# A change to a kernel

A Trainium2 kernel in raw Bass. Each change is traced through the code before it is run; then its result is given, and at the end why.

## The inputs

From the reference program:

~~~python
D_MODEL = 1024
BATCH = 1
SEQ = 512
DEPTH = 2
DEC_BATCH = 8
DEC_SEQ = 8
PAST_LEN = 256
PAGE_SIZE = 128
N_HEADS_A = 8
HEAD_DIM_A = 64
WIDTH_A = N_HEADS_A * HEAD_DIM_A
Q_BLOCK = 128
WIDTH_B = 512
N_BLOCKS_B = 8
BLOCK_B = WIDTH_B // N_BLOCKS_B
CONV_B = 4
LRU_C = 8.0
WIDTH_C = 512
CONV_C = 3
N_BRANCH = 3
FFN_HIDDEN = 2816
RMS_EPS = 1e-6
IN_SIZES = (WIDTH_A, WIDTH_A, WIDTH_A, N_HEADS_A, WIDTH_B, WIDTH_B, WIDTH_C, WIDTH_C, WIDTH_C, N_BRANCH * D_MODEL)
N_IN = 3 * WIDTH_A + N_HEADS_A + 2 * WIDTH_B + 3 * WIDTH_C + N_BRANCH * D_MODEL
N_MIX = WIDTH_A + WIDTH_B + WIDTH_C
kernel_name = 'fox_rglru_shortconv_macaron_step'
~~~

The reference program's inputs, by name, type and shape:

~~~text
x_prompt: float32 [1, 512, 1024]
x_sample: float32 [8, 8, 1024]
cache_k: float32 [20, 2, 128, 8, 64]
cache_v: float32 [20, 2, 128, 8, 64]
cache_logf: float32 [20, 2, 128, 8]
state_lru_h: float32 [8, 2, 512]
state_lru_conv: float32 [8, 2, 3, 512]
state_sc_conv: float32 [8, 2, 2, 512]
page_table: int32 [8, 2]
ffn1_norm: float32 [2, 1024]
ffn1_w_in: float32 [2, 1024, 5632]
ffn1_w_out: float32 [2, 2816, 1024]
mix_norm: float32 [2, 1024]
w_in: float32 [2, 1024, 7176]
b_forget: float32 [2, 8]
q_norm: float32 [2, 64]
k_norm: float32 [2, 64]
lru_conv_w: float32 [2, 4, 512]
lru_conv_b: float32 [2, 512]
lru_wa: float32 [2, 8, 64, 64]
lru_ba: float32 [2, 512]
lru_wx: float32 [2, 8, 64, 64]
lru_bx: float32 [2, 512]
lru_lambda: float32 [2, 512]
sc_conv_w: float32 [2, 3, 512]
w_branch: float32 [2, 1536, 1024]
w_out: float32 [2, 1024, 1024]
ffn2_norm: float32 [2, 1024]
ffn2_w_in: float32 [2, 1024, 5632]
ffn2_w_out: float32 [2, 2816, 1024]
~~~

## The kernel

This version passes the check below. Parts that the changes do not touch are left out, as marked.

~~~python
from contextlib import ExitStack
import concourse.bass as bass
import numpy as np
from concourse import mybir
F32 = mybir.dt.float32
F32R = mybir.dt.float32r
BF16 = mybir.dt.bfloat16
I32 = mybir.dt.int32
ALU = mybir.AluOpType
ACT = mybir.ActivationFunctionType
AX = mybir.AxisListType
P = 128
D = 1024
KD = D // P
DEPTH = 2
SEQ = 512
QB = SEQ // P
SB, ST = 8, 8
NS = SB * ST
N = SEQ + NS
HF = N // 2
H, HD = 8, 64
PAIRS = H // 2
# ... lines 24 to 26 left out
PAGE = 128
NPG = 2
PAST = NPG * PAGE
N_IN = 3 * WID + H + 2 * WID + 3 * WID + 3 * D
COL_Q, COL_K, COL_V, COL_F = 0, WID, 2 * WID, 3 * WID
# ... lines 32 to 37 left out
XB, XCW = UB - HB_, UC - HC_
SB0, SC0 = HB_ + SEQ, HC_ + SEQ
R_CW, R_CB, R_BA, R_BX, R_LAM, R_SW, R_H0, R_CS, R_SS, NR = 0, 4, 5, 6, 7, 8, 11, 19, 43, 59
O_HP, O_CP, O_SP, O_HS, O_CS, O_SS, NO = 0, 1, 4, 6, 14, 38, 54
# ... lines 42 to 56 left out
    def slot(self, k):
        return (self.first_tile + k) % 4
    def turn(self, k, layer, step=0):
        whole = self.plan["layer_tiles"] // 4
        return layer * whole + step * (self.tiles // 4) + (self.plan["before"] + self.first_tile + k) // 4
# ... lines 62 to 92 left out
def build(nc, t_in, t_out):
    S, plan = make_plan()
    with ExitStack() as ctx:
        ctx.enter_context(nc.allow_non_contiguous_dma(reason="one value per partition: forget biases"))
        def sem(name):
            return ctx.enter_context(nc.semaphore(name))
        def sb(name, shape, dt=F32, where=ctx):
            return where.enter_context(nc.sbuf_tensor(name, shape, dt))
        ps = [ctx.enter_context(nc.psum_tensor(f"ps{i}", [P, 2, 512], F32)) for i in range(4)]
        x = sb("x", [P, KD, N])
        hh = sb("hh", [P, KD, N], F32R)
        hl = sb("hl", [P, KD, N], F32R)
# ... lines 105 to 108 left out
        identb = sb("identb", [P, P], BF16)
        maskd = sb("maskd", [P, P], BF16)
# ... lines 111 to 125 left out
        small = sb("small", [P, 64])
        tmp = [sb(f"tmp{i}", [P, UB + 1]) for i in range(7)]
        ident = const[:, C_ID:C_ID + P]
# ... lines 129 to 136 left out
            rowsg = sb("rowsg", [26, DEPTH, P], F32, m)
            cmask = sb("cmask", [P, 2 * P], F32, m)
            spt = [sb(f"spt{i}", [P, DEPTH, 4], F32, m) for i in range(5)]
        with ExitStack() as m:
            yout = sb("yout", [P, 5, D], F32, m)
        with ExitStack() as m:
            o = sb("o", [P, 12, N], F32, m)
            with ExitStack() as m2:
# ... lines 145 to 151 stand in the diff
                kp = sb("kp", [P, N], F32, m2)
                cp = sb("cp", [96, SEQ], BF16, m2)
                ck = sb("ck", [96, SEQ], BF16, m2)
                cq = [sb(f"cq{i}", [96, SEQ], BF16, m2) for i in range(2)]
                rhss = sb("rhss", [P, 3 * P], F32, m2)
                lhss = sb("lhss", [P, P], F32, m2)
                qeo = [sb(f"qeo{i}", [P, P], F32, m2) for i in range(2)]
                cs = sb("cs", [P, PAST + ST], F32, m2)
                lfp = sb("lfp", [P, NPG, 2 * NS], F32, m2)
                lf = sb("lf", [F_W, N], F32, m2)
                vp = sb("vp", [P, 5, P], F32, m2)
                vtok = sb("vtok", [P, 5, WID], F32, m2)
                kout = sb("kout", [P, 5, P], F32, m2)
                lfo = sb("lfo", [P, 5, H], F32, m2)
# ... lines 166 to 181 left out
        x_loaded = sem("x_loaded")
        in_loaded, pages_loaded = sem("in_loaded"), sem("pages_loaded")
        unit_loaded = [sem(f"unit_loaded{i}") for i in range(2)]
        hi_ready, lo_ready = sem("hi_ready"), sem("lo_ready")
        filled = [sem(f"filled{i}") for i in range(4)]
        freed = [sem(f"freed{i}") for i in range(4)]
        consts_ready = sem("consts_ready")
        pre_done = sem("pre_done")
        sq_ready, sq_added = sem("sq_ready"), sem("sq_added")
        rstd_ready, hh_ready, h_ready = sem("rstd_ready"), sem("hh_ready"), sem("h_ready")
        by_ready, gelu_ready, gate_ready = sem("by_ready"), sem("gelu_ready"), sem("gate_ready")
        silu_ready, a_ready = sem("silu_ready"), sem("a_ready")
        wf_loaded, wf_hi, wf_ready = sem("wf_loaded"), sem("wf_hi"), sem("wf_ready")
# ... lines 195 to 205 stand in the diff
        m_ready = sem("m_ready")
        y_stored = sem("y_stored")
        def wait_apart(eng, what, value):
            if not isinstance(value, int):
                value = eng.snap(value)
                eng.compute_val(value)
            eng.wait_ge(pre_done, 1)
            eng.wait_ge(what, value)
        def cols(k):
            return ps[k][:, :, 0:HF]
        def chunk(buf, at):
# ... lines 217 to 222 stand in the diff
            if rowwise:
                return wraw[:, u, j * 4 * P:(j + 1) * 4 * P].rearrange("p (k c) -> p k c", c=P)
            return wraw[:, u, :].rearrange("p (k c) -> p k c", c=256)[:, :, j * P:(j + 1) * P]
        def split_tile(buf, j, rowwise=False):
            n = 4 if rowwise else KD
            return buf[:, j, 0:n * P].rearrange("p (k c) -> p k c", c=P)
        def ahead(st, k):
            k2 = k + 2
            rowwise = st is S["pair"] and k2 in (6, 7)
# ... lines 232 to 234 left out
        def _(sp):
# ... lines 236 to 240 left out
            for n, name in enumerate(("q_norm", "k_norm")):
                for e in range(2):
                    sp.dma_start(rowsg[24 + n:25 + n, :, HD * e:HD * (e + 1)], t_in[name].rearrange("(a l) d -> a l d", a=1)).then_inc(in_loaded, 16)
# ... lines 244 to 255 left out
            def load(st, k, L, i, *parts):
# ... lines 257 to 260 left out
                for name, k0, kc, c0, nc_ in parts:
                    src = t_in[name].rearrange("l (k p) n -> l p k n", p=P)[bass.ds(L, 1), :, k0:k0 + kc, bass.ds(c0, nc_)]
# ... lines 263 to 279 left out
            def past_forgets(L):
                norm = S["ffn1norm"]
                wait_apart(sp, filled[norm.slot(0)], norm.turn(0, L) + 1)
                sp.wait_ge(pages_loaded, 16)
                for s in range(SB):
                    for g in range(NPG):
                        page = sp.value_load(pages[0:1, s * NPG + g:s * NPG + g + 1], min_val=0, max_val=t_in["cache_k"].shape[0] - 1)
                        src = t_in["cache_logf"][bass.ds(page, 1), bass.ds(L, 1), :, :].rearrange("a b t h -> (a b t) h")
                        sp.dma_start(lfp[:, g, s * H:(s + 1) * H], src).then_inc(lfp_loaded, 16)
            with sp.Fori(0, DEPTH) as L:
                sp.wait_ge(wf_ready, L + 1)
                for e in range(2):
                    src = t_in["w_in"].rearrange("l (k p) n -> l p k n", p=P)[bass.ds(L, 1), :, :, COL_F:COL_F + H]
                    sp.dma_start(wfr[:, :, H * e:H * (e + 1)], src.rearrange("l p k n -> p (l k) n")).then_inc(wf_loaded, 16)
                ffn("ffn1", L)
                fv = S["fv"]
                for k in range(2):
                    load(fv, k, L, 0, ("w_in", 0, KD, COL_V + 256 * k, 256))
                pr = S["pair"]
                with sp.Fori(0, PAIRS) as p:
                    def pages_of(name):
                        for s in range(SB):
                            for g in range(NPG):
                                page = sp.value_load(pages[0:1, s * NPG + g:s * NPG + g + 1], min_val=0, max_val=t_in["cache_k"].shape[0] - 1)
                                src = t_in[name].rearrange("a l t h d -> a l t (h d)")[bass.ds(page, 1), bass.ds(L, 1), :, bass.ds(p * P, P)]
                                sp.dma_start(kv[:, s * NPG + g, :], src.rearrange("a b t n -> (a b t) n")).then_inc(kv_loaded, 16)
# ... lines 306 to 312 stand in the diff
                            sp.dma_start(wab[HD * e:HD * (e + 1), j, HD * e:HD * (e + 1)], src).then_inc(wab_loaded, 16)
                    pages_of("cache_k")
                    load(pr, 3, L, p, ("w_in", 0, KD, p * P + COL_SB, P))
                    wait_apart(sp, filled[pr.slot(8)], pr.turn(8, L, p) + 1)
                    pages_of("cache_v")
                mg = S["merge"]
                with sp.Fori(0, mg.steps) as i:
# ... lines 320 to 322 left out
                with sp.Fori(0, 2) as i:
                    for k in range(2):
                        load(S["out"], k, L, i, ("w_out", 0, KD, i * 512 + 256 * k, 256))
                ffn("ffn2", L)
            sp.wait_ge(lo_ready, 2 * DEPTH * plan["layer_units"] - 2 + AHEAD)
            src = t_in["w_out"].rearrange("l (k p) n -> l p k n", p=P)[0, :, :, 0:256]
            sp.dma_start(wraw[:, 0, :].rearrange("p (k c) -> p k c", c=256), src).then_inc(unit_loaded[0], 32)
# ... lines 330 to 342 left out
        def _(pe):
            def wait_psum(st, k, L, i=0):
                pe.wait_ge(freed[st.slot(k)], st.turn(k, L, i))
# ... lines 346 to 357 left out
            def plain(st, k, w, chunks, rhs_hi, rhs_lo, L, i=0, before=None):
                wait_weights(st, w, L, i)
                wait_psum(st, k, L, i)
                project(st.slot(k), w, chunks, rhs_hi, rhs_lo, before=before).then_inc(filled[st.slot(k)], 1)
# ... lines 362 to 414 left out
            with pe.Fori(0, DEPTH) as L:
# ... lines 416 to 449 left out
                for g in range(NPG):
                    last = pe.transpose(ps[fv.slot(3)][:, 0, g * P:(g + 1) * P], lfp[:, g, :], ident)
                pe.wait_ge(rstd_ready, L + 1)
                for b in range(5):
                    tok = slice(b * P, b * P + P) if b < 4 else slice(N - P, N)
                    out = ps[fv.slot(3)][:, 1, b * P:(b + 1) * P] if b < 4 else ps[fv.slot(3)][:, 0, 2 * P:3 * P]
                    last = pe.transpose(out, tmp[6][:, tok], ident)
# ... lines 457 to 463 left out
                for b in range(5):
                    tok = slice(b * P, b * P + P) if b < 4 else slice(N - P, N)
                    last = pe.transpose(ps[fv.slot(7)][:, 0, b * H:(b + 1) * H], lf[0:H, tok], ident[0:H, 0:H])
                last.then_inc(filled[fv.slot(7)], 1)
                pr = S["pair"]
                with pe.Fori(0, PAIRS) as p:
                    it = L * PAIRS + p
                    plain(pr, 0, 0, range(KD), hh, hl, L, p)
                    plain(pr, 1, 1, range(KD), hh, hl, L, p)
                    plain(pr, 2, 2, range(KD), hh, hl, L, p)
                    for k in (3, 4):
                        pe.wait_ge(qk_squared, it * 2 + (k - 2))
                        wait_psum(pr, k, L, p)
                        for half in range(2):
                            last = pe.matmul(ps[pr.slot(k)][:, half, 0:HF], bones, tmp[k - 3][:, half * HF:half * HF + HF], start=True, stop=True)
                        last.then_inc(filled[pr.slot(k)], 1)
                    plain(pr, 5, 3, range(KD), hh, hl, L, p)
                    plain(pr, 6, 4, range(KD), hh, hl, L, p)
                    pe.wait_ge(kv_loaded, it * 512 + 256)
                    for k in (7, 8):
                        wait_psum(pr, k, L, p)
                        for g in range(8):
# ... lines 486 to 505 stand in the diff
                    out = ps[pr.slot(13)][:, 0, :]
                    pe.matmul(out[:, 0:3 * P], lhss[:], rhss[:], start=True, stop=False, skip_group_check=True)
                    pe.matmul(out[:, PAST:PAST + P], identb[:], masks[:], start=False, stop=False, skip_group_check=True)
                    for q in qeo:
# ... lines 510 to 522 stand in the diff
                        wait_psum(pr, k, L, p)
                        for half in range(2):
                            last = pe.matmul(ps[pr.slot(k)][:, half, 0:XB // 2], wab[:, k - 15, :],
                                             tmp[3][:, half * (XB // 2):(half + 1) * (XB // 2)], start=True, stop=True)
                        last.then_inc(filled[pr.slot(k)], 1)
                    offs = [0, P, 3 * P, 6 * P]
                    koffs = [0, 4 * P, 7 * P, 9 * P]
                    def transposed(e, k0):
                        pe.wait_ge(prob_ready, it * 3 + (e + 1))
                        for kb in range(QB):
                            k = k0 + kb // 2
                            if kb % 2 == 0:
                                wait_psum(pr, k, L, p)
                            for qb in range(kb, QB):
                                last = pe.transpose(ps[pr.slot(k)][:, kb % 2, (qb - kb) * P:(qb - kb + 1) * P],
# ... lines 538 to 551 stand in the diff
                    for c in range(3):
                        last = pe.transpose(ps[pr.slot(19)][:, 0, c * P:(c + 1) * P], probs[:, c * P:(c + 1) * P], ident)
                    last.then_inc(filled[pr.slot(19)], 1)
                    wait_weights(pr, 6, L, p)
                    wait_psum(pr, 20, L, p)
# ... lines 557 to 576 stand in the diff
                for t in range(4):
                    last = pe.transpose(ps[st.slot(0)][0:NO, 0, t * P:(t + 1) * P], fout[:, t, :], ident)
                last.then_inc(filled[st.slot(0)], 1)
                mg = S["merge"]
                with pe.Fori(0, mg.steps) as i:
                    for b in range(3):
                        for j in range(2):
                            plain(mg, 4 * b + j, 4 * b + j, range(KD), hh, hl, L, i)
                        pe.wait_ge(o_ready, L * 12 + 4 * (b + 1))
                        for j in range(2, 4):
                            plain(mg, 4 * b + j, 4 * b + j, range(4 * b, 4 * b + 4), oh, ol, L, i)
                with pe.Fori(0, 2) as i:
                    for k in range(4):
                        plain(S["out"], k, k, range(KD), mh, ml, L, i, before=(lambda c: pe.wait_ge(m_ready, L * 8 + (c + 1))) if k == 0 else None)
                ffn("ffn2", 2, L)
                for g in range(plan["tiles_used"], plan["layer_tiles"]):
                    pe.wait_ge(freed[g % 4], L * (plan["layer_tiles"] // 4) + (PRE_TILES + g) // 4)
                    pe.transpose(ps[g % 4][:, 0, 0:P], ident, ident).then_inc(filled[g % 4], 1)
            post = DEPTH * plan["layer_tiles"] + PRE_TILES
            last_st = S["ffn2"][-1][1]
            for k in range(4):
                pe.wait_ge(freed[last_st.slot(k)], last_st.turn(k, DEPTH - 1, 1) + 1)
            for b in range(5):
# ... lines 600 to 602 left out
                for c in range(KD):
                    last = pe.transpose(ps[g % 4][:, c // 4, (c % 4) * P:(c % 4 + 1) * P], x[:, c, tok], ident)
                last.then_inc(filled[g % 4], 1)
        @block.scalar
        def _(act):
            def wait_tile(st, k, L, i=0):
                act.wait_ge(filled[st.slot(k)], st.turn(k, L, i) + 1)
            def split_ahead(st, w, k, L, i=0, into=whi):
                if k is not None:
                    wait_tile(st, k, L, i)
                u, j, rowwise = ahead(st, w)
                base = st.first_unit + u
                slot = base % 2
                act.wait_ge(unit_loaded[slot], L * (plan["layer_units"] // 2 * 32) + i * (st.units // 2 * 32) + (base // 2 + 1) * 32)
                act.activation(split_tile(into, j, rowwise), raw_tile(slot, j, rowwise), ACT.Copy).then_inc(hi_ready, 1)
# ... lines 618 to 676 left out
            with act.Fori(0, DEPTH) as L:
# ... lines 678 to 693 left out
                for u in range(2):
                    k = (1, 4)[u]
                    wait_tile(fv, k, L)
                    for b in range(5):
                        if b == 4:
                            wait_tile(fv, k + 1, L)
                        ins = act.activation(vtok[:, b, u * 256:(u + 1) * 256],
# ... lines 701 to 708 left out
                with act.Fori(0, PAIRS) as p:
                    it = L * PAIRS + p
                    def free(k):
                        return freed[pr.slot(k)]
                    for k in (0, 1):
                        split_ahead(pr, k, k, L, p)
                        act.wait_ge(free(k), pr.turn(k, L, p) + 1)
                        act.activation(tmp[k][:, 0:N], (qp, kp)[k][:], ACT.Square).then_inc(qk_squared, 1)
                    split_ahead(pr, 2, 2, L, p)
                    for k in (3, 4):
                        wait_tile(pr, k, L, p)
                        act.activation(two(tmp[k - 3][:, 0:N]), cols(pr.slot(k)), ACT.Sqrt, bias=eps[:, 0:1]).then_inc(free(k), 1)
                    split_ahead(pr, 3, 5, L, p)
                    act.activation(two(chunk(o, p + 4)), cols(pr.slot(5)), ACT.Copy).then_inc(free(5), 1)
                    split_ahead(pr, 4, 6, L, p)
                    act.activation(two(tmp[5][:, 0:N]), cols(pr.slot(6)), ACT.Copy).then_inc(free(6), 1)
                    for k in (7, 8):
                        wait_tile(pr, k, L, p)
                        act.activation(kpt[:, (k - 7) * 1024:(k - 6) * 1024], ps[pr.slot(k)][:, :, :].rearrange("p b n -> p (b n)"), ACT.Copy)\
# ... lines 728 to 769 stand in the diff
                    act.activation(chunk(o, p + 4), chunk(o, p + 4), ACT.Gelu_apprx_tanh).then_inc(gelu_ready, 1)
                    act.wait_ge(root_in, it + 1)
# ... lines 772 to 788 stand in the diff
                wait_tile(st, 0, L)
                act.wait_ge(f_ready, L + 1)
                for c in range(12):
                    act.activation(oh[:, c, :], o[:, c, :], ACT.Copy).then_inc(oh_ready, 1)
                act.activation(frow[:, :], ps[st.slot(0)][0:NO, 0, :], ACT.Copy).then_inc(freed[st.slot(0)], 1)
                mg = S["merge"]
                with act.Fori(0, mg.steps) as i:
                    for b in range(3):
                        for j in range(4):
                            k = 4 * b + j
                            split_ahead(mg, k, k, L, i)
                            if j < 2:
                                act.wait_ge(freed[mg.slot(k)], mg.turn(k, L, i) + 1)
# ... lines 802 to 807 left out
                for g in range(plan["tiles_used"], plan["layer_tiles"]):
                    act.wait_ge(filled[g % 4], L * (plan["layer_tiles"] // 4) + (PRE_TILES + g) // 4 + 1)
                    act.activation(small[:, 60:61], ps[g % 4][:, 0, 0:1], ACT.Copy).then_inc(freed[g % 4], 1)
# ... lines 811 to 817 left out
        def _(dve):
            def wait_tile(st, k, L, i=0):
                dve.wait_ge(filled[st.slot(k)], st.turn(k, L, i) + 1)
            def split_ahead(st, w, L, i=0, hi=whi, lo=wlo):
                u, j, rowwise = ahead(st, w)
                slot = (st.first_unit + u) % 2
                dve.wait_ge(hi_ready, st.unit(0, L, i) * 2 + (w + 3))
                dve.tensor_tensor(split_tile(lo, j, rowwise), raw_tile(slot, j, rowwise), split_tile(hi, j, rowwise).bitcast(F32),
                                  ALU.subtract).then_inc(lo_ready, 1)
# ... lines 827 to 925 left out
            with dve.Fori(0, DEPTH) as L:
# ... lines 927 to 992 left out
                with dve.Fori(0, PAIRS) as p:
                    it = L * PAIRS + p
                    def free(k):
                        return freed[pr.slot(k)]
# ... lines 997 to 1012 left out
                    bx, norm = ps[pr.slot(2)], tmp[6]
# ... lines 1014 to 1027 left out
                    for par in range(2):
                        for e in range(2):
                            hs = slice(HD * e, HD * (e + 1))
                            dst = qeo[par][hs, :].rearrange("p (a b h q) -> p a b h q", b=2, h=2, q=ST)[:, :, par, e, :]
                            src = qp[hs, SEQ:N].rearrange("p (a b q) -> p a b q", b=2, q=ST)[:, :, par, :]
                            ins = dve.tensor_copy(dst, src)
                    ins.then_inc(qk_ready, 1)
                    def taps(out, u, n, w0, kw, bias):
                        if bias is None:
                            dve.tensor_scalar(out[:, 0:n], u[:, 0:n], prow[:, w0:w0 + 1], None, ALU.mult)
                        else:
                            dve.tensor_scalar(out[:, 0:n], u[:, 0:n], prow[:, w0:w0 + 1], prow[:, bias:bias + 1], ALU.mult, ALU.add)
                        for j in range(1, kw):
                            dve.drain()
                            ins = dve.scalar_tensor_tensor(out=out[:, 0:n], in0=u[:, j:j + n], scalar=prow[:, w0 + j:w0 + j + 1],
                                                           in1=out[:, 0:n], op0=ALU.mult, op1=ALU.add)
                        return ins
                    split_ahead(pr, 3, L, p)
# ... lines 1046 to 1103 stand in the diff
                    dve.tensor_tensor(oc[:, 0:HF], uc[:, 0:HF], sbp[:, 0, 0:HF], ALU.mult)
                    dve.tensor_tensor(oc[:, HF:SEQ], uc[:, HF:SEQ], sbp[:, 1, 0:SEQ - HF], ALU.mult)
                    ocs = o[:, bass.ds(p + 8, 1), SEQ:N].rearrange("p a (s t) -> p (a s) t", t=ST)
                    dve.tensor_tensor(ocs, sequences(uc, SC0, STEP_C, 0, ST), sbp[:, 1, SEQ - HF:HF].rearrange("p (s t) -> p s t", t=ST), ALU.mult).then_inc(free(20), 1)
                    split_ahead(pr, 6, L, p)
                    split_ahead(pr, 7, L, p)
                    dve.drain()
                    dve.wait_ge(root_ready, it + 1)
                    dve.tensor_tensor(I_[:, 0:XB], I_[:, 0:XB], T_[:, 0:XB], ALU.mult)
                    dve.tensor_tensor(small[:, 48:56], one_each(A, 0), prow[:, R_H0:R_H0 + SB], ALU.mult)
                    dve.drain()
                    dve.tensor_tensor(one_each(I_, 0), one_each(I_, 0), small[:, 48:56], ALU.add)
# ... lines 1116 to 1119 left out
                    dve.wait_ge(gelu_ready, it + 1)
# ... lines 1121 to 1168 left out
        def _(pool):
# ... lines 1170 to 1179 left out
            with pool.Fori(0, DEPTH) as L:
                add_squares(L * 24 + 8)
                fv, pr, st = S["fv"], S["pair"], S["state"]
                for k in (1, 2, 4, 5):
                    wait_apart(pool, freed[fv.slot(k)], fv.turn(k, L) + 1)
                dst = t_out["prompt_v"].rearrange("a l (b p) h d -> l p (a b) (h d)", p=P)[bass.ds(L, 1)]
                pool.dma_start(dst.rearrange("l p b n -> p (l b) n"), vtok[:, 0:4, :]).then_inc(v_stored, 16)
                dst = t_out["sample_v"].rearrange("s l t h d -> l s t (h d)")[bass.ds(L, 1)].rearrange("l s t n -> (l s) t n")
                pool.dma_start(dst, vtok[NS:P, 4, :]).then_inc(v_stored, 16)
                wait_apart(pool, freed[fv.slot(7)], fv.turn(7, L) + 1)
                dst = t_out["prompt_logf"].rearrange("a l (b p) h -> l p (a b) h", p=P)[bass.ds(L, 1)]
                pool.dma_start(dst.rearrange("l p b n -> p (l b) n"), lfo[:, 0:4, :]).then_inc(lf_stored, 16)
                dst = t_out["sample_logf"].rearrange("s l t h -> l s t h")[bass.ds(L, 1)].rearrange("l s t n -> (l s) t n")
                pool.dma_start(dst, lfo[NS:P, 4, :]).then_inc(lf_stored, 16)
# ... lines 1194 to 1200 stand in the diff
                    pool.dma_start(dst.rearrange("l s t n -> (l s) t n"), kout[NS:P, 4, :])\
                        .then_inc(k_stored, 16)
                wait_apart(pool, freed[st.slot(0)], st.turn(0, L) + 1)
                for name, r, n in (("prompt_lru_h", O_HP, 1), ("prompt_lru_conv", O_CP, HB_), ("prompt_sc_conv", O_SP, HC_),
                                   ("sample_lru_h", O_HS, SB), ("sample_lru_conv", O_CS, HB_), ("sample_sc_conv", O_SS, HC_)):
                    out = t_out[name]
                    if len(out.shape) == 3:
                        dst = out[:, bass.ds(L, 1), :].rearrange("s l n -> (s l) n")
                        pool.dma_start(dst, frow[r:r + n, :]).then_inc(f_stored, 16)
                    elif name.startswith("prompt"):
                        dst = out[:, bass.ds(L, 1), :, :].rearrange("s l r n -> (s l r) n")
                        pool.dma_start(dst, frow[r:r + n, :]).then_inc(f_stored, 16)
                    else:
                        dst = out[:, bass.ds(L, 1), :, :].rearrange("s l r n -> (s l) r n")
                        pool.dma_start(dst, frow[r:r + n * SB, :]).then_inc(f_stored, 16)
# ... lines 1216 to 1248 left out
def kernel(**inputs):
# ... lines 1250 to 1256 left out
    t_in = {name[3:]: nc.dram_tensor(name, a.shape, _mybir.dt.from_np(a.dtype), kind="ExternalInput").ap()
            for name, a in arrays.items()}
    t_out = {name: nc.dram_tensor(f"out_{name}", shape, _mybir.dt.float32, kind="ExternalOutput").ap()
# ... lines 1260 to 1263 left out
~~~

## The check

Each version is built for the chip and then run in the instruction-level simulator with its race detector on. The run must end, and the outputs must be finite and agree with the reference within bounds. A version can fail by a data race, a semaphore race, a deadlock, NaN or inf, wrong values, a read of memory that it has not written, or a refusal by the build. The simulator fills memory that was never written with NaN and refuses most reads of bytes that still belong to an earlier tile.

## Change 1, to the kernel above

~~~diff
--- before.py
+++ after.py
@@ -145,7 +145,7 @@
                 kv = sb("kv", [P, SB * NPG, P], F32, m2)
                 kpt = sb("kpt", [P, SB * PAST], F32, m2)
                 prob = [sb(f"prob{i}", [P, 10 * P], F32, m2) for i in range(2)]
-                probt = sb("probt", [P, 10 * P], F32, m2)
+                probt = [sb("probt", [P, 10 * P], F32, m2), kpt[:, 6 * P:16 * P]]
                 probs = sb("probs", [P, 3 * P], F32, m2)
                 probst = sb("probst", [P, 3 * P], F32, m2)
                 qp = sb("qp", [P, N], F32, m2)
@@ -195,11 +195,12 @@
         lfp_loaded, lfp_ready = sem("lfp_loaded"), sem("lfp_ready")
         absz_ready, expz_ready, logf_ready = sem("absz_ready"), sem("expz_ready"), sem("logf_ready")
         v_stored, k_stored, lf_stored, f_stored = sem("v_stored"), sem("k_stored"), sem("lf_stored"), sem("f_stored")
+        sample_pv, sample_rows = sem("sample_pv"), sem("sample_rows")
         kv_loaded, wab_loaded = sem("kv_loaded"), sem("wab_loaded")
         qk_squared, qk_ready = sem("qk_squared"), sem("qk_ready")
         xc_ready = sem("xc_ready")
         max_ready, exp_ready, prob_ready = sem("max_ready"), sem("exp_ready"), sem("prob_ready")
-        pv_done, vp_ready = sem("pv_done"), sem("vp_ready")
+        logits_ready, vp_ready = sem("logits_ready"), sem("vp_ready")
         gates_ready, root_in, root_ready = sem("gates_ready"), sem("root_in"), sem("root_ready")
         f_ready = sem("f_ready")
         oh_ready, o_ready = sem("oh_ready"), sem("o_ready")
@@ -217,6 +218,13 @@
             return buf[:, bass.ds(at, 1), :].rearrange("p a n -> p (a n)")
         def norm_gain(L, at):
             return gains[:, bass.ds(L, 1), bass.ds(at, 1)].rearrange("p l n -> p (l n)")
+        LOGIT_ORDER = ((0, 2, 3, 1), (1, 0, 2, 3))
+        def logits(e, qb):
+            pr = S["pair"]
+            if qb == 1:
+                return ps[pr.slot(10)][:, e, 0:2 * P]
+            own = ps[pr.slot((9, 11)[e])]
+            return own[:, 1, :] if qb == 3 else own[:, 0, 0:P] if qb == 0 else own[:, 0, P:4 * P]
         def two(ap):
             return ap.rearrange("p (b n) -> p b n", b=2)
         def raw_tile(u, j, rowwise=False):
@@ -306,7 +314,7 @@
                     load(pr, 0, L, p, ("w_in", 0, KD, p * P + COL_Q, P), ("w_in", 0, KD, p * P + COL_K, P))
                     load(pr, 1, L, p, ("w_in", 0, KD, p * P + COL_BX, P), ("w_in", 0, KD, p * P + COL_BY, P))
                     load(pr, 2, L, p, ("w_in", 0, KD, p * P + COL_SC, P), ("w_in", 0, KD, p * P + COL_SX, P))
-                    wait_apart(sp, filled[pr.slot(21)], pr.turn(21, L, p) - 5)
+                    wait_apart(sp, filled[pr.slot(23)], pr.turn(23, L, p) - 5)
                     for j, name in enumerate(("lru_wa", "lru_wx")):
                         for e in range(2):
                             src = t_in[name][bass.ds(L, 1), bass.ds(p * 2 + e, 1), :, :].rearrange("a b i j -> (a b i) j")
@@ -486,20 +494,25 @@
                             last = pe.transpose(ps[pr.slot(k)][:, g // 4, (g % 4) * P:(g % 4 + 1) * P], kv[:, (k - 7) * 8 + g, :], ident)
                         last.then_inc(filled[pr.slot(k)], 1)
                     pe.wait_ge(qk_ready, it + 1)
-                    for e in range(2):
-                        for qb in range(QB):
-                            k = 9 + 2 * e + qb // 2
-                            if qb % 2 == 0:
-                                wait_psum(pr, k, L, p)
-                            n = (qb + 1) * P
-                            out = ps[pr.slot(k)][:, qb % 2, :]
+                    for k in (9, 10, 11):
+                        wait_psum(pr, k, L, p)
+                    for qb in (0, 2, 1, 3):
+                        n = (qb + 1) * P
+                        qs = slice(qb * P, (qb + 1) * P)
+                        for e in range(2):
                             hs = slice(HD * e, HD * (e + 1))
-                            qs = slice(qb * P, (qb + 1) * P)
-                            pe.matmul(out[:, 0:n], qp[hs, qs], kp[hs, 0:n], start=True, stop=False)
-                            pe.matmul(out[:, 0:n], cq[e][:, qs], ck[:, 0:n], start=False, stop=False)
-                            last = pe.matmul(out[:, qb * P:n], identb[:], maskd[:], start=False, stop=True)
-                            if qb % 2:
-                                last.then_inc(filled[pr.slot(k)], 1)
+                            pe.matmul(logits(e, qb), qp[hs, qs], kp[hs, 0:n], start=True, stop=False, skip_group_check=True)
+                        for e in range(2):
+                            pe.matmul(logits(e, qb), cq[e][:, qs], ck[:, 0:n], start=False, stop=False, skip_group_check=True)
+                        for e in range(2):
+                            last = pe.matmul(logits(e, qb)[:, qb * P:n], identb[:], maskd[:], start=False, stop=True, skip_group_check=True)
+                            if qb == 3:
+                                last.then_inc(filled[pr.slot((9, 11)[e])], 1)
+                        if qb == 1:
+                            last.then_inc(filled[pr.slot(10)], 1)
+                        elif qb == 2:
+                            last.then_inc(logits_ready, 1)
+                    plain(pr, 12, 5, range(KD), hh, hl, L, p)
                     wait_psum(pr, 13, L, p)
                     for k in (7, 8):
                         pe.wait_ge(freed[pr.slot(k)], pr.turn(k, L, p) + 1)
@@ -510,13 +523,14 @@
                         pe.matmul(out[:, PAST:PAST + P], q[:], kp[:, N - P:N], start=False, stop=False, skip_group_check=True)
                     for s in range(SB):
                         quad = slice(32 * (s // 2), 32 * (s // 2) + 32)
-                        pe.matmul(out[quad, 0:PAST], qeo[s % 2][:, quad], kpt[:, s * PAST:(s + 1) * PAST],
-                                  start=False, stop=(s == SB - 1), skip_group_check=True, tile_position=(0, quad.start))
-                    pe.transpose(ps[pr.slot(13)][:, 0, 3 * P:4 * P], kp[:, N - P:N], ident)
+                        last = pe.matmul(out[quad, 0:PAST], qeo[s % 2][:, quad], kpt[:, s * PAST:(s + 1) * PAST],
+                                         start=False, stop=(s == SB - 1), skip_group_check=True, tile_position=(0, quad.start))
+                    last.then_inc(filled[pr.slot(13)], 1)
+                    wait_psum(pr, 14, L, p)
+                    pe.transpose(ps[pr.slot(14)][:, 0, 0:P], kp[:, N - P:N], ident)
                     for b in range(4):
-                        last = pe.transpose(ps[pr.slot(13)][:, 1, b * P:(b + 1) * P], kp[:, b * P:(b + 1) * P], ident)
-                    last.then_inc(filled[pr.slot(13)], 1)
-                    plain(pr, 14, 5, range(KD), hh, hl, L, p)
+                        last = pe.transpose(ps[pr.slot(14)][:, 1, b * P:(b + 1) * P], kp[:, b * P:(b + 1) * P], ident)
+                    last.then_inc(filled[pr.slot(14)], 1)
                     pe.wait_ge(xc_ready, it + 1)
                     pe.wait_ge(wab_loaded, it * 64 + 64)
                     for k in (15, 16):
@@ -538,14 +552,14 @@
                                                     prob[e][:, offs[qb] + kb * P:offs[qb] + (kb + 1) * P], ident)
                             if kb % 2:
                                 last.then_inc(filled[pr.slot(k)], 1)
-                    def weighted(e):
-                        k = (18, 23)[e]
-                        pe.wait_ge(freed[pr.slot(k)], pr.turn(k, L, p) + 1)
+                    def weighted():
+                        for k in (18, 22):
+                            pe.wait_ge(freed[pr.slot(k)], pr.turn(k, L, p) + 1)
                         for kb in range(QB):
-                            last = pe.matmul(ps[pr.slot(21)][HD * e:HD * (e + 1), 0, kb * P:SEQ], vp[:, kb, HD * e:HD * (e + 1)],
-                                             probt[:, koffs[kb]:koffs[kb] + (QB - kb) * P], start=(kb == 0), stop=(kb == QB - 1),
-                                             skip_group_check=True)
-                        return last
+                            for e in range(2):
+                                pe.matmul(ps[pr.slot(23)][HD * e:HD * (e + 1), 0, kb * P:SEQ], vp[:, kb, HD * e:HD * (e + 1)],
+                                          probt[e][:, koffs[kb]:koffs[kb] + (QB - kb) * P], start=(kb == 0), stop=(kb == QB - 1),
+                                          skip_group_check=True)
                     transposed(0, 17)
                     pe.wait_ge(prob_ready, it * 3 + 3)
                     wait_psum(pr, 19, L, p)
@@ -557,20 +571,31 @@
                     project(pr.slot(20), 6, range(4), hh, hl, stop=False)
                     wait_weights(pr, 7, L, p)
                     project(pr.slot(20), 7, range(4, KD), hh, hl, start=False).then_inc(filled[pr.slot(20)], 1)
+                    transposed(1, 21)
                     pe.wait_ge(vp_ready, it + 1)
-                    wait_psum(pr, 21, L, p)
-                    weighted(0).then_inc(pv_done, 1)
-                    transposed(1, 22)
+                    wait_psum(pr, 23, L, p)
                     pe.wait_ge(freed[pr.slot(19)], pr.turn(19, L, p) + 1)
                     pe.wait_ge(kv_loaded, it * 512 + 512)
-                    out = ps[pr.slot(21)][:, 1, :]
-                    pe.matmul(out[:, 0:P], vp[:, 4, :], probst[:, 2 * P:3 * P], start=True, stop=False, skip_group_check=True)
-                    for s in range(SB):
-                        rs = slice(16 * s, 16 * s + 16)
+                    out = ps[pr.slot(23)][:, 1, :]
+                    own = vp[:, 4:5, :].to_broadcast([P, 2, P])
+                    pe.matmul(out[:, 0:2 * P].rearrange("p (a n) -> p a n", a=2), probst[:, 2 * P:3 * P], own,
+                              start=True, stop=False, skip_group_check=True)
+                    for par in range(2):
                         for g in range(NPG):
-                            pe.matmul(out[:, rs], kv[:, s * NPG + g, :], probst[:, g * P + 16 * s:g * P + 16 * s + 16],
-                                      start=False, stop=(s == SB - 1 and g == NPG - 1), skip_group_check=True)
-                    weighted(1).then_inc(filled[pr.slot(21)], 1)
+                            for i in range(4):
+                                s = 2 * i + par
+                                quad = slice(32 * i, 32 * i + 32)
+                                last = pe.matmul(out[quad, par * P:(par + 1) * P], probst[:, g * P + 32 * i:g * P + 32 * i + 32],
+                                                 kv[:, s * NPG + g, :], start=False, stop=(g == NPG - 1), skip_group_check=True,
+                                                 tile_position=(0, 32 * i))
+                    last.then_inc(sample_pv, 1)
+                    weighted()
+                    pe.wait_ge(sample_rows, it + 1)
+                    for par in range(2):
+                        dst = out[:, 2 * P:3 * P].rearrange("p (i b c) -> p i b c", b=2, c=16)[:, :, par, :]
+                        pick = ident.rearrange("p (i b c) -> p i b c", b=2, c=16)[:, :, par, :]
+                        last = pe.matmul(dst, probs[:, par * P:(par + 1) * P], pick, start=(par == 0), stop=True, skip_group_check=True)
+                    last.then_inc(filled[pr.slot(23)], 1)
                 st = S["state"]
                 pe.wait_ge(f_ready, L + 1)
                 wait_apart(pe, freed[st.slot(0)], st.turn(0, L))
@@ -728,42 +753,48 @@
                             .then_inc(free(k), 1)
                     for e in range(2):
                         act.wait_ge(max_ready, it * 3 + (e + 1))
-                        for qb in range(QB):
-                            k = 9 + 2 * e + qb // 2
+                        for qb in LOGIT_ORDER[e]:
                             n = (qb + 1) * P
                             off = (0, P, 3 * P, 6 * P)[qb]
-                            ins = act.activation(prob[e][:, off:off + n], ps[pr.slot(k)][:, qb % 2, 0:n], ACT.Exp,
+                            ins = act.activation(prob[e][:, off:off + n], logits(e, qb)[:, 0:n], ACT.Exp,
                                                  bias=small[:, 4 * e + qb:4 * e + qb + 1], accum_out=small[:, 16 + 4 * e + qb:17 + 4 * e + qb])
-                            if qb % 2:
-                                ins.then_inc(free(k), 1)
+                            if (e, qb) == (0, 3):
+                                ins.then_inc(free(9), 1)
+                            elif (e, qb) == (1, 1):
+                                ins.then_inc(free(10), 1)
+                            elif (e, qb) == (1, 3):
+                                ins.then_inc(free(11), 1)
+                            elif (e, qb) == (0, 1):
+                                ins.then_inc(exp_ready, 1)
+                    split_ahead(pr, 5, 12, L, p)
                     act.wait_ge(max_ready, it * 3 + 3)
                     act.activation(probs[:], ps[pr.slot(13)][:, 0, 0:3 * P], ACT.Exp, bias=small[:, 8:9], accum_out=small[:, 24:25])\
-                        .then_inc(exp_ready, 1)
-                    act.activation(kout[:, 4, :], ps[pr.slot(13)][:, 0, 3 * P:4 * P], ACT.Copy)
-                    act.activation(kout[:, 0:4, :].rearrange("p b n -> p (b n)"), ps[pr.slot(13)][:, 1, :], ACT.Copy).then_inc(free(13), 1)
-                    split_ahead(pr, 5, 14, L, p)
+                        .then_inc(free(13), 1)
+                    wait_tile(pr, 14, L, p)
+                    act.activation(kout[:, 4, :], ps[pr.slot(14)][:, 0, 0:P], ACT.Copy)
+                    act.activation(kout[:, 0:4, :].rearrange("p b n -> p (b n)"), ps[pr.slot(14)][:, 1, :], ACT.Copy).then_inc(free(14), 1)
                     for k in (15, 16):
                         wait_tile(pr, k, L, p)
                         act.activation(tmp[(4, 1)[k - 15]][:, 0:XB].rearrange("p (b n) -> p b n", b=2), ps[pr.slot(k)][:, :, 0:XB // 2],
                                        ACT.Sigmoid, bias=prow[:, R_BA + (k - 15):R_BA + 1 + (k - 15)]).then_inc(free(k), 1)
                     act.wait_ge(free(16), pr.turn(16, L, p) + 1)
-                    act.wait_ge(free(14), pr.turn(14, L, p) + 1)
+                    act.wait_ge(free(12), pr.turn(12, L, p) + 1)
                     act.activation(tmp[0][:, 0:XB], tmp[4][:, 0:XB], ACT.Exp, scale=nbias[:, 0:1])
                     act.activation(tmp[5][:, 0:XB], tmp[4][:, 0:XB], ACT.Tanh, scale=nbias[:, 1:2])
                     act.drain()
                     act.activation(tmp[4][:, 0:XB], tmp[0][:, 0:XB], ACT.Square).then_inc(gates_ready, 1)
-                    def copy_pt(k0):
+                    def copy_pt(e, k0):
                         for kb in range(QB):
                             k = k0 + kb // 2
                             if kb % 2 == 0:
                                 wait_tile(pr, k, L, p)
                             w = (QB - kb) * P
                             off = (0, 4 * P, 7 * P, 9 * P)[kb]
-                            ins = act.activation(probt[:, off:off + w], ps[pr.slot(k)][:, kb % 2, 0:w], ACT.Copy)
+                            ins = act.activation(probt[e][:, off:off + w], ps[pr.slot(k)][:, kb % 2, 0:w], ACT.Copy)
                             if kb == 1:
                                 ins.then_inc(free(k), 1)
                         ins.then_inc(free(k0 + 1), 1)
-                    copy_pt(17)
+                    copy_pt(0, 17)
                     act.wait_ge(by_ready, it + 1)
                     wait_tile(pr, 19, L, p)
                     act.activation(probst[:], ps[pr.slot(19)][:, 0, 0:3 * P], ACT.Copy).then_inc(free(19), 1)
@@ -772,17 +803,18 @@
                     act.activation(tmp[5][:, 0:XB], tmp[5][:, 0:XB], ACT.Sqrt, bias=eps[:, 1:2]).then_inc(root_ready, 1)
                     split_ahead(pr, 6, 20, L, p)
                     split_ahead(pr, 7, 20, L, p)
-                    act.wait_ge(pv_done, it + 1)
-                    copy_pt(22)
-                    wait_tile(pr, 21, L, p)
+                    copy_pt(1, 21)
+                    act.wait_ge(sample_pv, it + 1)
+                    act.activation(probs[:, 0:2 * P], ps[pr.slot(23)][:, 1, 0:2 * P], ACT.Copy).then_inc(sample_rows, 1)
+                    wait_tile(pr, 23, L, p)
                     op = o[:, bass.ds(p, 1), :].rearrange("p a n -> p (a n)")
-                    act.activation(op[:, 0:SEQ], ps[pr.slot(21)][:, 0, :], ACT.Copy)
+                    act.activation(op[:, 0:SEQ], ps[pr.slot(23)][:, 0, :], ACT.Copy)
                     for e in range(2):
                         hs = slice(HD * e, HD * (e + 1))
-                        src = ps[pr.slot(21)][hs, 1, 0:P].rearrange("p (s c) -> p s c", c=16)[:, :, ST * e:ST * (e + 1)]
+                        src = ps[pr.slot(23)][hs, 1, 2 * P:3 * P].rearrange("p (s c) -> p s c", c=16)[:, :, ST * e:ST * (e + 1)]
                         dst = o[hs, bass.ds(p, 1), SEQ:N].rearrange("p a (s t) -> p (a s) t", t=ST)
                         ins = act.activation(dst, src, ACT.Copy)
-                    ins.then_inc(free(21), 1)
+                    ins.then_inc(free(23), 1)
                     act.wait_ge(k_stored, it * 32 + 32)
                 act.drain()
                 st = S["state"]
@@ -1046,58 +1078,70 @@
                     taps(tmp[3], u, XB, R_CW, CONV_B, R_CB).then_inc(xc_ready, 1)
                     dve.tensor_copy(fcol[:, O_CP:O_CP + HB_], u[:, SEQ:SEQ + HB_])
                     dve.tensor_copy(fcol[:, O_CS:O_CS + SB * HB_].rearrange("p (s r) -> p s r", r=HB_), sequences(u, SB0, STEP_B, ST, HB_))
-                    for e in range(2):
-                        for qb in range(QB):
-                            k = 9 + 2 * e + qb // 2
-                            if qb % 2 == 0:
-                                wait_tile(pr, k, L, p)
-                            dve.tensor_reduce(small[:, 32 + 4 * e + qb:33 + 4 * e + qb], ps[pr.slot(k)][:, qb % 2, 0:(qb + 1) * P], AX.X, ALU.max)
+                    sc_ = tmp[5]
+                    dve.wait_ge(free(6), pr.turn(6, L, p) + 1)
+                    dve.tensor_tensor(sc_[:, 0:N], sc_[:, 0:N], norm[:, 0:N], ALU.mult)
+                    dve.drain()
+                    dve.tensor_tensor(sc_[:, 0:N], sc_[:, 0:N], norm[:, 0:N], ALU.mult)
+                    def maximum(e, qb):
+                        return dve.tensor_reduce(small[:, 32 + 4 * e + qb:33 + 4 * e + qb], logits(e, qb)[:, 0:(qb + 1) * P], AX.X, ALU.max)
+                    def negated(e):
                         dve.drain()
                         dve.tensor_scalar(small[:, 4 * e:4 * e + 4], small[:, 32 + 4 * e:36 + 4 * e], -1.0, None, ALU.mult).then_inc(max_ready, 1)
-                    wait_tile(pr, 13, L, p)
-                    dve.tensor_reduce(small[:, 9:10], ps[pr.slot(13)][:, 0, 0:3 * P], AX.X, ALU.max)
-                    dve.drain()
-                    dve.tensor_scalar(small[:, 8:9], small[:, 9:10], -1.0, None, ALU.mult).then_inc(max_ready, 1)
-                    split_ahead(pr, 4, L, p)
-                    for e in range(2):
-                        dve.wait_ge(free(10 + 2 * e), pr.turn(10 + 2 * e, L, p) + 1)
+                    def scaled(e):
                         dve.reciprocal(small[:, 40 + 4 * e:44 + 4 * e], small[:, 16 + 4 * e:20 + 4 * e])
                         dve.drain()
                         for qb in range(QB):
                             off, n = (0, P, 3 * P, 6 * P)[qb], (qb + 1) * P
                             ins = dve.tensor_scalar(prob[e][:, off:off + n], prob[e][:, off:off + n], small[:, 40 + 4 * e + qb:41 + 4 * e + qb], None, ALU.mult)
                         ins.then_inc(prob_ready, 1)
+                    dve.wait_ge(logits_ready, it + 1)
+                    for e in range(2):
+                        maximum(e, 0)
+                        maximum(e, 2)
+                    wait_tile(pr, 10, L, p)
+                    for e in range(2):
+                        maximum(e, 1)
+                    wait_tile(pr, 9, L, p)
+                    maximum(0, 3)
+                    negated(0)
+                    wait_tile(pr, 11, L, p)
+                    maximum(1, 3)
+                    negated(1)
+                    split_ahead(pr, 4, L, p)
                     dve.wait_ge(exp_ready, it + 1)
-                    dve.reciprocal(small[:, 10:11], small[:, 24:25])
-                    dve.drain()
-                    dve.tensor_scalar(probs[:], probs[:], small[:, 10:11], None, ALU.mult).then_inc(prob_ready, 1)
-                    dve.tensor_tensor(chunk(o, p + 4), chunk(o, p + 4), norm[:, 0:N], ALU.mult).then_inc(by_ready, 1)
-                    sc_ = tmp[5]
-                    dve.wait_ge(free(6), pr.turn(6, L, p) + 1)
-                    dve.tensor_tensor(sc_[:, 0:N], sc_[:, 0:N], norm[:, 0:N], ALU.mult)
-                    dve.drain()
-                    dve.tensor_tensor(sc_[:, 0:N], sc_[:, 0:N], norm[:, 0:N], ALU.mult)
-                    dve.drain()
-                    wait_tile(pr, 14, L, p)
-                    sx = ps[pr.slot(14)]
+                    scaled(0)
+                    dve.wait_ge(free(11), pr.turn(11, L, p) + 1)
+                    scaled(1)
+                    wait_tile(pr, 12, L, p)
+                    sx = ps[pr.slot(12)]
                     dve.memset(u[:, 0:HC_], 0.0)
                     cseq = u[:, SC0:SC0 + SB * STEP_C].rearrange("p (s c) -> p s c", c=STEP_C)
                     dve.tensor_tensor(u[:, HC_:HC_ + HF], sc_[:, 0:HF], sx[:, 0, 0:HF], ALU.mult)
                     dve.tensor_tensor(u[:, HC_ + HF:HC_ + SEQ], sc_[:, HF:SEQ], sx[:, 1, 0:SEQ - HF], ALU.mult)
                     dve.tensor_copy(cseq[:, :, 0:HC_], prow[:, R_SS:R_SS + SB * HC_].rearrange("p (s r) -> p s r", r=HC_))
                     dve.tensor_tensor(cseq[:, :, HC_:STEP_C], sc_[:, SEQ:N].rearrange("p (s t) -> p s t", t=ST),
-                                      sx[:, 1, SEQ - HF:HF].rearrange("p (s t) -> p s t", t=ST), ALU.mult).then_inc(free(14), 1)
+                                      sx[:, 1, SEQ - HF:HF].rearrange("p (s t) -> p s t", t=ST), ALU.mult).then_inc(free(12), 1)
+                    dve.tensor_tensor(chunk(o, p + 4), chunk(o, p + 4), norm[:, 0:N], ALU.mult).then_inc(by_ready, 1)
+                    wait_tile(pr, 13, L, p)
+                    dve.tensor_reduce(small[:, 9:10], ps[pr.slot(13)][:, 0, 0:3 * P], AX.X, ALU.max)
                     dve.drain()
+                    dve.tensor_scalar(small[:, 8:9], small[:, 9:10], -1.0, None, ALU.mult).then_inc(max_ready, 1)
+                    split_ahead(pr, 5, L, p)
+                    dve.wait_ge(free(13), pr.turn(13, L, p) + 1)
+                    dve.reciprocal(small[:, 10:11], small[:, 24:25])
+                    dve.drain()
+                    dve.tensor_scalar(probs[:], probs[:], small[:, 10:11], None, ALU.mult).then_inc(prob_ready, 1)
                     uc = kpt
                     taps(uc, u, XCW, R_SW, CONV_C, None)
                     dve.tensor_copy(fcol[:, O_SP:O_SP + HC_], u[:, SEQ:SEQ + HC_])
                     dve.tensor_copy(fcol[:, O_SS:O_SS + SB * HC_].rearrange("p (s r) -> p s r", r=HC_), cseq[:, :, ST:STEP_C])
-                    split_ahead(pr, 5, L, p)
                     A, I_, R_, T_, XC_ = tmp[0], tmp[1], tmp[4], tmp[5], tmp[3]
                     dve.wait_ge(gates_ready, it + 1)
                     dve.scalar_tensor_tensor(out=T_[:, 0:XB], in0=R_[:, 0:XB], scalar=1.0, in1=T_[:, 0:XB], op0=ALU.add, op1=ALU.mult)\
                         .then_inc(root_in, 1)
                     dve.tensor_tensor(I_[:, 0:XB], I_[:, 0:XB], XC_[:, 0:XB], ALU.mult)
+                    dve.drain()
                     wait_tile(pr, 20, L, p)
                     sbp = ps[pr.slot(20)]
                     oc = o[:, bass.ds(p + 8, 1), :].rearrange("p a n -> p (a n)")
@@ -1194,7 +1238,7 @@
                 with pool.Fori(0, PAIRS) as p:
                     wait_apart(pool, filled[pr.slot(13)], pr.turn(13, L, p) + 1)
                     pool.tensor_copy(vp[:], vtok[:, :, bass.ds(p * P, P)]).then_inc(vp_ready, 1)
-                    wait_apart(pool, freed[pr.slot(13)], pr.turn(13, L, p) + 1)
+                    wait_apart(pool, freed[pr.slot(14)], pr.turn(14, L, p) + 1)
                     dst = t_out["prompt_k"].rearrange("a l (b p) h d -> l p (a b) (h d)", p=P)[bass.ds(L, 1), :, :, bass.ds(p * P, P)]
                     pool.dma_start(dst.rearrange("l p b n -> p (l b) n"), kout[:, 0:4, :]).then_inc(k_stored, 16)
                     dst = t_out["sample_k"].rearrange("s l t h d -> l s t (h d)")[bass.ds(L, 1), :, :, bass.ds(p * P, P)]
~~~

### Trace

1. The hunks in order.
- `probt` becomes a list: its own buffer, and `kpt[:, 6 * P:16 * P]` (columns 768..2047).
- Semaphores `sample_pv`, `sample_rows` and `logits_ready` are added; `pv_done` goes.
- `logits(e, qb)` maps the logits onto tiles 9, 10, 11.
- sp waits on tile 23 instead of 21 before loading `wab`.
- pe: new logits order, sx moves from tile 14 to 12, key transposes move from 13 to 14, e=1 transposes move to 21/22, PV and sample PV go to tile 23, and pick matmuls are added.
- act: exp order, kout from 14, `copy_pt(e, k0)`, and `sample_rows`.
- dve: sc_ work moves earlier, maxima and scalings are reordered, `split_ahead(pr, 5)` moves earlier, one drain is added.
- pool: waits on freed 14.

2. Logit banks. With `slot(k)=(first_tile+k)%4`, tiles 9, 10, 11 are three distinct slots. Tile 9 holds e0: bank 0 has qb0 in 0:128 and qb2 in 128:512 (384 wide, n=384), and bank 1 has qb3. Tile 10 bank e holds qb1 in 0:256. Tile 11 holds e1 likewise. All widths match.

3. Start flags in a shared bank. qb0's group is three matmuls, the last with stop. qb2 then starts in the same bank with `start=True`, which clears that bank's bits but no data. qb0 is already complete, so nothing is lost. The e0 and e1 groups interleave but sit in different banks (tile 9 against tile 11, tile 10 bank 0 against bank 1). Mask matmuls with start=False land on columns whose bits their own group set. For qb2, `logits(e,2)[:, 256:384]` is 128 wide. Correct.

4. Row tiles. `qp[hs, qs]` with K=64 at partition 0 or 64 makes e0 and e1 different row tiles, adjacent in issue. The Trainium skill's PSUM page says different row tiles must not write one bank at once. e0 writes tile 9 or tile 10 bank 0, and e1 writes tile 11 or bank 1, so the banks differ. The following `cq` matmuls have K=96, rows 0-95. `cq[0]` at e0's bank follows the e1 K=64 matmul. The e0 K=64 matmul into the same bank sits two back; MATMULs complete in program order. The old code put K=64 and K=96 back to back in one bank, so the new spacing is wider.

5. DVE against PE on tiles 9 and 11. `logits_ready` is raised once per e at qb 2, but only through `elif qb == 2` outside the e loop, so `last` is e=1's mask: one increment per pair. The DVE wait is `it + 1`. It then reads bank 0 of tiles 9 and 11 (qb0, qb2) while PE writes tile 10 and bank 1 of 9 and 11. The banks are disjoint. qb order is 0, 2, 1, 3, so bank 0 is finished. PE in-order completion covers e0's matmuls.

6. Tile 10: `filled` once after qb1's e1, and DVE waits. Tiles 9 and 11 fill at qb3. The `filled` increments per slot are one per tile. The order 10, 9, 11 is across different slots, so each slot's count stays monotone. Freed: 9 at (0,3), 10 at (1,1), 11 at (1,3). `LOGIT_ORDER[0]=(0,2,3,1)` and `LOGIT_ORDER[1]=(1,0,2,3)`: (0,1) increments exp_ready as last of e0, (1,3) is last of e1.

7. Could ACT and DVE read one bank together? ACT waits `max_ready` it*3+1, raised by `negated(0)`. ACT's e0 exps read tile 9 banks 0 and 1, then tile 10 bank 0. DVE meanwhile reads `maximum(1, 3)`, tile 11 bank 1. `maximum(1,1)` on tile 10 bank 1 precedes negated(0). ACT's e1 exps come after max_ready it*3+2, so tile 11 is idle by then. No collision.

8. Does `negated(0)` see complete maxima? It drains first. `small[:, 32:36]` holds qb0..3 of e0, all written. The exps write 16..19, and `scaled(0)` waits exp_ready `it+1`, raised by (0,1), the last e0 exp. `scaled(1)` waits free(11), raised by the last e1 exp. The exp_ready count is one per pair, since the probs exp now increments free(13) instead.

9. Tile count. Old tiles were 0..23 with slots 21 (PV), 22, 23. New are 21, 22 (transposes) and 23 (PV). Each is filled once and freed once: 12 by DVE at `free(12)`, 13 by ACT after the exp, 14 by ACT after kout, 21/22 by `copy_pt`, 23 by ACT. Tile 13's DVE max read precedes max_ready, which ACT waits on, so free(13) covers it.

10. Order of slot reuse on PE. Tile 12 needs tile 8 freed; ACT copies kpt for 7 and 8 before the exps. Tile 13 needs tile 9 freed, 14 needs 10, 15 needs 11, 16 needs 12. Tile 16 therefore depends on DVE's sx, which waits only tile 12 and free(11). Tile 17 needs 13 freed: ACT's probs exp after max_ready 3. ACT does `split_ahead(pr, 5, 12)` first: tile 12 filled and the unit loaded.

11. Weights. DVE's `split_ahead(pr, 5)` waits hi_ready for w=5, which ACT raises before the max_ready-3 wait. DVE calls it after raising that count. PE's tile 12 consumes weight 5, written by earlier `split_ahead(pr, 3)`, as `ahead` is two on. DVE's split 3 precedes the maxima; ACT's split 3 is at tile 5. PE reaching tile 12 needs lo for w=5 from split 3: present. Split 5's destination is w=7, reusing a buffer whose last reader is presumably tile 12's matmul (w=5); who orders lo? DVE waits hi_ready, and ACT waited tile 12. Closed. Split 4 destination replaces w=4's buffer, and ACT waited tile 6 for it.

12. Deadlock around `wab`: sp waits `turn(23) - 5`, in units of slot turns, where 21 was used before. Tile 23 and its -5: whole pair is 24 tiles, 6 turns per slot, so turn(23,p)-5 equals turn(23,p-1)+1, i.e. the previous pair's tile 23 filled. At p=0 it names a tile of the fv stage at that slot. The last wab readers (15,16) precede tile 23 on PE. DVE's and ACT's prow use is not printed in this wait. Since the old value likewise named the previous pair's PV tile, `wait_apart(sp, ...)` keeps its meaning.

13. sp loads kv: cache_k of the next pair overwrites `kv` holding cache_v. Its readers are now the sample PV matmuls before tile 23's fill, so the tile-23 wait covers them. Cache_v is loaded after filled 8 (K transposes). PE waits kv_loaded it*512+512.

14. `kpt` aliasing. Columns 768..2047 become probt[1]. Readers of kpt: sample-logit matmuls into tile 13. Writer: ACT `copy_pt(1,21)` after waiting tile 21, filled after tile 13 on PE. `uc = kpt` holds the convolution: XCW = UC - HC_, HC_=2. Prompt 512 plus 8 sequences of STEP_C=10 gives UC = 2+512+80 = 594, XCW = 592, below 768. The DVE write of uc follows wait free(13), whose chain includes filled 13. Next pair's ACT kpt write waits tile 7, after tile 23's PE reads. DVE's uc reads end at free(20), before tile 20's slot is reused, hence before next tile 7. Closed.

15. `probt[0]` next pair: `copy_pt(0,17)` at next pair follows the PE PV reads by filled order. In `weighted`, waits on freed 18 and 22 cover both `copy_pt` ends, and ACT in-order with 17 and 21 earlier.

16. Sample PV. `own` = vp[:,4:5,:] broadcast to [P,2,P], moving; stationary probst own block. Output [q rows, 256]: row r, column (par, d). The first matmul's `out` view and `own` both have 3-D shapes. Group: start=True whole 128 partitions, bits cleared for bank 1 and set on 0:256. Then 32-row quads: stationary `probst[:, g*P+32i : +32]` gives 32 rows holding sequences 2i and 2i+1, moving kv of s=2i+par. Rows 16..31 of par 0 are garbage cross terms, discarded by `pick`. Column tile `(0, 32*i)` matches quad start; kv K=128.

17. pick: rows of `probs[:, par*P:...]` are token rows; `out = probs.T @ pick` gives [d, token] for tokens with b=par. `dst` for par takes `[:, :, par, :]`, an [P,4,16] strided output, 64 columns. Row index i*32+b*16+c matches s=2i+b, c within 16 (8 per head). Correct.

18. Flags in the pick: par 0 `start=True` clears bank 1 bits. `weighted` writes bank 0, a different bank. The sample rows were already copied out (`sample_rows` wait). par 1 uses start=False: its columns' bits are clear from par 0's start, since par 0 set only its own strided columns. Thus it overwrites. The skill says a strided output sets bits only on the columns it addresses, and the simulator follows written bits.

19. ACT reads bank 1 of slot(23) columns 0:256 while PE runs `weighted()` into bank 0: separate banks. `sample_pv` is raised by the last quad matmul. `probs` overwrite: ACT writes 0:256; its earlier readers are the tile-19 transposes, and ACT waited tile 19. DVE's scale of probs precedes via prob_ready 3. Next pair's exp of probs waits max_ready, behind filled 13, after PE's pick reads. Closed.

20. `weighted` interleaves e in bank 0: partitions 0-63 and 64-127, different quadrants, so each `start=(kb==0)` clears only its own quadrants. K=128 for both. The accumulation for kb>0 covers columns kb*P.., bits set.

21. Wait cycle check near the end: PE `transposed(1,21)` waits prob_ready it*3+2 and freed 17, 18. ACT frees these in `copy_pt(0,17)`, before by_ready. But prob_ready is raised by scaled(0), scaled(1), probs: order 1, 2, 3. ACT's `copy_pt(1,21)` waits only tiles. PE's vp_ready from pool waits filled 13. Pool's vp write over the previous pair's PE reads: filled 13 follows. Fine.

22. DVE sc_: `tmp[5]` written by ACT at tile 6, wait free(6) precedes. But DVE uses free(6) before the maxima; ACT reaches tile 6 after `split_ahead(pr, 4, 6)`, needing no later DVE action. ACT's Tanh into tmp[5] now waits free(12), after DVE's reads of sc_. The second multiply's drain before sx use: many drains intervene (`negated`). norm = tmp[6] unchanged. by_ready now precedes tile 13's max; chunk(o, p+4) came from ACT tile 5, ordered by free(6) on ACT's queue.

23. `u` rewritten for the short convolution after the sx memset: prior readers are taps and fcol copies on DVE, drained by `negated`. After writing u, `dve.drain()` occurs following the tile-13 max, before `taps(uc, u...)`. ACT's Exp on tmp[0] waits free(12): if u is tmp-based, its own lines are omitted. tmp[4] and tmp[1] sigmoid outputs unchanged in order. The added drain orders I_ and uc before reads; uc's final tap is covered by it.

24. kout: ACT writes it after tile 14, ending the previous pair with `k_stored, it*32+32`; pool waits freed 14. The kout drain is by semaphore. Pool's `turn(14)` matches.

25. Weighing. Every count closes; the riskiest new access is the alias `probt[1]` over `kpt`, closed by uc's 592 columns and PE's filled 21 following tile 13. The next is the par-1 pick with start=False, closed by par 0's bank clear. The residual risk is in omitted lines and builder checks on the broadcast operand. The forecast is a pass.

Verdict before the run: it passes the check (chance of passing: 77 in 100).

### Result

The version passed the check. It also gave the right result on a Trainium2 chip.

## Why change 1 passed

A near version failed with a data race:

~~~text
PsumBankConflict: PSUM bank conflict (core 0): DVE READ(ps3) and the earlier PE WRITE(ps3) both use PSUM bank 6, partitions 0-31, and nothing orders them: the earlier instruction is PE instruction #3802 and engine DVE is only synchronized with PE instructions through #3791.
Prior Instruction I-4148 :  PE Matmult out=[dt.float32@ps3_set+384:[[1024, 128], [1, 128]]] in=[dt.bfloat16@maskd_set:[[128, 128], [1, 128]], dt.bfloat16@identb_set:[[128, 128], [1, 128]]] start_tensor_calc=False stop_tensor_calc=True tile_size=(128, 128) tile_position=(0, 0) 
[cut]
~~~

From that version to this one:

~~~diff
--- before.py
+++ after.py
@@ -497,5 +497,5 @@
                     for k in (9, 10, 11):
                         wait_psum(pr, k, L, p)
-                    for qb in range(QB):
+                    for qb in (0, 2, 1, 3):
                         n = (qb + 1) * P
                         qs = slice(qb * P, (qb + 1) * P)
@@ -511,5 +511,5 @@
                         if qb == 1:
                             last.then_inc(filled[pr.slot(10)], 1)
-                        elif qb < 3:
+                        elif qb == 2:
                             last.then_inc(logits_ready, 1)
                     plain(pr, 12, 5, range(KD), hh, hl, L, p)
@@ -1096,13 +1096,11 @@
                             ins = dve.tensor_scalar(prob[e][:, off:off + n], prob[e][:, off:off + n], small[:, 40 + 4 * e + qb:41 + 4 * e + qb], None, ALU.mult)
                         ins.then_inc(prob_ready, 1)
-                    dve.wait_ge(logits_ready, it * 2 + 1)
+                    dve.wait_ge(logits_ready, it + 1)
                     for e in range(2):
                         maximum(e, 0)
+                        maximum(e, 2)
                     wait_tile(pr, 10, L, p)
                     for e in range(2):
                         maximum(e, 1)
-                    dve.wait_ge(logits_ready, it * 2 + 2)
-                    for e in range(2):
-                        maximum(e, 2)
                     wait_tile(pr, 9, L, p)
                     maximum(0, 3)
@@ -1144,4 +1142,5 @@
                         .then_inc(root_in, 1)
                     dve.tensor_tensor(I_[:, 0:XB], I_[:, 0:XB], XC_[:, 0:XB], ALU.mult)
+                    dve.drain()
                     wait_tile(pr, 20, L, p)
                     sbp = ps[pr.slot(20)]
~~~

The easiest place to break is PSUM bank sharing. `logits` puts a head's qb 0 (`own[:, 0, 0:P]`) and qb 2 (`own[:, 0, P:4 * P]`) in bank 0 of one tile. DVE takes maxima from that bank while PE is still working. `for qb in (0, 2, 1, 3)` finishes both blocks of bank 0 first. `elif qb == 2` raises `logits_ready` only then, and DVE waits for `it + 1`. PE's remaining logits go to tile 10 and to bank 1 of tiles 9 and 11.

The near version ran qb in order and raised `logits_ready` after qb 0 and again after qb 2. DVE passed `it * 2 + 1` after qb 0, with qb 2 still to be written in the same bank. The message names a PE write at ps3+384, 128 wide, with `maskd`/`identb`. Column 128 + 256 = 384 is qb 2's mask. Each qb issues six matmuls, so e = 0's mask of qb 2 is the eleventh after the increment, which fits #3802 against #3791 if the ids are consecutive. The DVE read is likely `maximum(0, 0)`.

The rule is in the message and on the PSUM page: two engines must be ordered per bank and quadrant, even at disjoint columns. The added `dve.drain()` does not bear on this conflict.

The trace in hindsight. Step 5 decided it: bank 0 is finished before DVE reads, and PE then writes other banks. Step 7 does the same for ACT against DVE. One false phrase, in step 5: "raised once per e at qb 2"; the increment is outside the e loop, so it is once per pair, as that sentence itself then says. Step 25 ranked the `kpt` alias and the second pick matmul as riskiest, while the near version broke at the bank that step 5 closes. Step 11 ("presumably") rested on left-out lines for the weight buffers, and step 23 on those that define `u`. The pass settles in the simulator the doubts about the broadcast `own` and the strided `pick` output; the chip's right result is separate evidence.

To carry over. When a consumer engine is let in before a PSUM tile is complete, list every later write of the producer to the same bank and quadrant, disjoint columns included, and check that each of them either comes before the semaphore is raised or waits for the consumer's read, as the pick matmuls wait for `sample_rows`.
